# A change to a kernel

A Trainium2 kernel in raw Bass. Each change is traced through the code before it is run; then its result is given, and at the end why.

## The inputs

From the reference program:

~~~python
D_MODEL = 1024
BATCH = 1
SEQ = 128
DEPTH = 1
DEC_BATCH = 1
DEC_SEQ = 512
PAST_LEN = 128
GRID_W = 64
SSD_EXPAND = 2
SSD_D_INNER = SSD_EXPAND * D_MODEL
SSD_HEADDIM = 64
SSD_HEADS = SSD_D_INNER // SSD_HEADDIM
SSD_GROUPS = 8
D_STATE = 128
CONV_W = 5
CHUNK = 128
XBC_DIM = SSD_D_INNER + 2 * SSD_GROUPS * D_STATE
N_HEADS = 16
N_KV_HEADS = 4
HEAD_DIM = D_MODEL // N_HEADS
Q_BLOCK = 128
ROPE_THETA = 10000.0
N_KEYS = 128
N_EXPERTS = N_KEYS * N_KEYS
PEER_HEADS = 8
PEER_TOPK = 16
PEER_DQ = 256
TOK_BLOCK = 128
EPS = 1e-6
IN_SIZES = (SSD_D_INNER, XBC_DIM, SSD_HEADS, SSD_HEADS, N_HEADS * HEAD_DIM,
            N_KV_HEADS * HEAD_DIM, N_KV_HEADS * HEAD_DIM, D_MODEL, D_MODEL)
IN_DIM = SSD_D_INNER + XBC_DIM + 2 * SSD_HEADS + N_HEADS * HEAD_DIM + 2 * N_KV_HEADS * HEAD_DIM + 2 * D_MODEL
kernel_name = "hybrid_ssd_gqa_peer_diffusion_step"
~~~

## The kernel

This version passes the check below. Parts that the changes do not touch are left out, as marked.

~~~python
from contextlib import ExitStack
import concourse.bass as bass
from concourse import mybir
F32 = mybir.dt.float32
F32R = mybir.dt.float32r
U32 = mybir.dt.uint32
BF16 = mybir.dt.bfloat16
ALU = mybir.AluOpType
ACT = mybir.ActivationFunctionType
AX = mybir.AxisListType
P = 128
D = 1024
KD = D // P
T = 640
NT = T // P
TH = T // 2
EPS = 1e-6
UC = 256
HEADS, HP, NS, GROUPS = 32, 64, 128, 8
HPG = HEADS // GROUPS
DI = HEADS * HP
NH, NKV, HD = 16, 4, 64
PAST = 128
PH, TOPK, NKEYS = 8, 16, 128
SLOTS = PH * TOPK
NTS = 2
TS = NTS * P
TD = T - TS
NTD = NT - NTS
RING = 8
CW = 5
# ... lines 32 to 62 left out
        self.nc, self.K = nc, K
    def load(self, sp, n, slot):
        K = self.K
# ... lines 66 to 70 left out
        K = self.K
# ... lines 72 to 76 left out
        K = self.K
# ... lines 78 to 87 left out
def phase_modulate(nc, K, ctx):
    S = Stream(nc, K)
    sem = K.phase_semaphores(ctx)
    sb = lambda n, s, d=F32: ctx.enter_context(nc.sbuf_tensor(n, s, d))
    qt, kt = K.QT[:, :, :].rearrange("p k t -> p (k t)"), K.KT[:, :, :].rearrange("p k t -> p (k t)")
# ... lines 93 to 103 left out
    row = sb("m_row", [P, 2 * UC])
# ... lines 105 to 116 left out
    with nc.Block() as block:
# ... lines 118 to 146 left out
        def _(act):
# ... lines 148 to 158 left out
            for t in range(NT):
                for h in range(2):
                    act.wait_ge(xT_done, 2 * t + h + 1)
                    nc.scalar.activation(xT[:, 4 * h:4 * h + 4, t * P:(t + 1) * P], ps_x[t % 3][h][:, :, :], ACT.Copy).then_inc(xT_ev, 1)
            act.wait_ge(ada_used, 2)
            nc.scalar.activation(row[:, :], ps_row[:, :], ACT.Copy).then_inc(row_done, 1)
            act.wait_ge(dtw_in, 16)
            nc.scalar.activation(K.whi[1][:, 0:KD * 64], dtw[:, :], ACT.Copy).then_inc(dtw_hi, 1)
            act.wait_ge(xT_ev, 2 * NT)
            act.wait_ge(scale_done, 4)
            for kd in range(KD):
                for g, cols in ((group(0), slice(0, P)), (group(1), slice(P, T))):
                    nc.scalar.activation(xT[:, kd, cols], xT[:, kd, cols], ACT.Identity, scale=K.mul1[:, kd, g:g + 1],
                                         bias=K.add1[:, kd, g:g + 1]).then_inc(hf_done, 1)
# ... lines 173 to 175 left out
            for h in range(2):
                nc.scalar.activation(dtT[0:64, h * TH:(h + 1) * TH], ps_x[0][h][:, :, :].rearrange("p a c -> p (a c)")[0:64, 0:TH], ACT.Copy).then_inc(dt_ev, 1)
        @block.vector
        def _(dve):
# ... lines 180 to 188 left out
            nc.vector.reciprocal(rstd[:, :], rstd[:, :]).then_inc(rstd_done, 1)
# ... lines 190 to 214 left out
            def transposes(t):
                pe.wait_ge(xn_done, t + 1)
                for h in range(2):
                    if t >= 3:
                        pe.wait_ge(xT_ev, 2 * (t - 3) + h + 1)
                    for k in range(4):
                        kd = 4 * h + k
                        mm = nc.tensor.transpose(ps_x[t % 3][h][:, k, :], xt[:, t, kd * P:(kd + 1) * P], K.ident[:, :])
                    mm.then_inc(xT_done, 1)
# ... lines 224 to 250 left out
def phase_tokens(nc, K, ctx):
    S = Stream(nc, K)
    sem = K.phase_semaphores(ctx)
    sb = lambda n, s, d=F32: ctx.enter_context(nc.sbuf_tensor(n, s, d))
    PAIRS = N_TOK // 2
    QH, KH = 8, NKV
    PARTS = (3, 4, 2, 5)
# ... lines 258 to 261 left out
    ps_t = [ctx.enter_context(nc.psum_tensor(f"t_pt{i}", [P, 4, P], F32)) for i in range(2)]
    ps_cum = [ps_t[i][:, :, :].rearrange("p a c -> p (a c)")[:, 0:3 * NT * HEADS].rearrange("p (r x) -> p r x", r=3) for i in range(2)]
    ada = [sb(f"t_ada{j}", [P, KD * UC]) for j in range(4)]
    bias = sb("dt_bias", [P, 64]); nega = sb("nega", [P, 64])
# ... lines 266 to 275 left out
    row = sb("q_row", [P, 2 * UC]); b_row = sb("q_brow", [P, 2 * UC])
# ... lines 277 to 301 left out
    with nc.Block() as block:
        @block.sync
        def _(sp):
            def ada_load(b):
                if b:
                    sp.wait_ge(ada_used, b)
                for j in range(4):
                    sp.dma_start(ada[j][:, :], K.w_ada[4 * PARTS[b] + j]).then_inc(ada_in[j], 16)
            sp.dma_start(bias[:, 0:32], bc(K.dt_bias_f)).then_inc(par_in, 16)
            sp.dma_start(bias[:, 32:64], bc(K.dt_bias_b)).then_inc(par_in, 16)
# ... lines 312 to 318 left out
            sp.dma_start(K.vals[:, NT, :], K.cache_v).then_inc(cv_in, 16)
# ... lines 320 to 338 left out
            sp.dma_start(K.out_new_v, K.vals[:, 0, :]).then_inc(v_out, 16)
# ... lines 340 to 358 left out
        def _(act):
            def square(i, t):
# ... lines 361 to 363 left out
                if i == 2:
                    nc.scalar.activation(K.vals[:, t, :], ps[t][:, n:2 * UC], ACT.Copy).then_inc(v_done, 1)
# ... lines 366 to 370 left out
            def evacuate(g):
                n = turn[g]
                act.wait_ge(tr_done, n + 1)
                if g == 0:
                    out = K.KT[:, :, T:T + PAST]
                else:
                    i, t = (g - 1) // NT, (g - 1) % NT
                    cols = slice(t * P, (t + 1) * P)
                    out = K.QT[:, 4 * i:4 * i + 4, cols] if i < 2 else K.KT[:, :, cols]
                nc.scalar.activation(out, ps_t[n % 2][:, :, :], ACT.Copy).then_inc(tr_ev, 1)
            act.wait_ge(par_in, 64)
            nc.scalar.activation(nega[:, :], nega[:, :], ACT.Exp).then_inc(na_done, 1)
            act.wait_ge(ax_done, 1)
            nc.scalar.activation(ex[:, :, :], ax[:, :, :], ACT.Exp, scale=-1.0).then_inc(ex_done, 1)
# ... lines 385 to 387 left out
            for j in range(2):
                nc.scalar.activation(K.decay[:, 3 * j:3 * j + 3, :], ps_cum[j], ACT.Exp).then_inc(cum_exp, 1)
            S.hi(act, 2, 0)
            for i in range(PAIRS):
# ... lines 392 to 403 left out
                if i == 0:
                    act.wait_ge(ada_used, 2)
                    nc.scalar.activation(row[:, :], ps_row[:, :], ACT.Copy).then_inc(row_ev, 1)
# ... lines 407 to 417 left out
        def _(dve):
            k = [0]
            def link(ins):
                k[0] += 1
                ins.then_inc(chain, 1)
                dve.wait_ge(chain, k[0])
            heads = lambda ap: ap.rearrange("p (h d) -> p h d", d=HD)
            def normed(i, t):
# ... lines 426 to 458 left out
                for f, (j, op) in enumerate(((0, ALU.subtract), (1, ALU.add))):
                    link(nc.vector.tensor_tensor(t1[:, 0:n], a, tab(0, j), ALU.mult))
                    link(nc.vector.tensor_tensor(t2[:, 0:n], b, tab(1, 1 - j), ALU.mult))
                    last = nc.vector.tensor_tensor(qo[:, :, :, f, :], t1[:, 0:n], t2[:, 0:n], op)
# ... lines 463 to 497 left out
            for i in range(PAIRS):
# ... lines 499 to 502 left out
                if i == 0:
                    dve.wait_ge(small, 32)
                    dve.wait_ge(tr_done, turn[COLS] + 1)
                    for b in range(2):
                        nc.vector.tensor_tensor(modc[:, 8 * b:8 * b + 8, :].rearrange("p (j h) c -> p j h c", h=2),
                                                ps_t[turn[COLS] % 2][:, 2 * b:2 * b + 2, :].rearrange("p h (j x) -> p j h x", j=4)[:, :, :, 0:2],
# ... lines 509 to 522 left out
        def _(pe):
            def rows(b):
# ... lines 525 to 531 left out
            def transposes(g):
                n = turn[g]
                if g == 0:
                    pe.wait_ge(ck_done, 2)
                elif g == COLS:
                    pe.wait_ge(row_ev, 1)
                else:
                    pe.wait_ge(src_done, g)
                if n >= 2:
                    pe.wait_ge(tr_ev, n - 1)
                for j in range(4):
                    if g == 0:
                        src = ckd[:, j, :, :].rearrange("p c d -> p (c d)")
                    else:
                        src = (row if g == COLS else qr[g % 3])[:, j * P:(j + 1) * P]
                    mm = nc.tensor.transpose(ps_t[n % 2][:, j, :], src, K.ident[:, :])
                mm.then_inc(tr_done, 1)
            def unit(u):
# ... lines 550 to 552 left out
                for t in range(NT):
                    if s == 0 and i:
                        pe.wait_ge(x_read, NT * (i - 1) + t + 1)
                    tc = slice(t * P, (t + 1) * P)
# ... lines 557 to 565 left out
            for t in range(NT):
                mm = nc.tensor.transpose(ps_dt[:, t, :], dtT[0:64, t * P:(t + 1) * P], K.ident[0:64, 0:64])
# ... lines 568 to 570 left out
            for j, tris in enumerate(((K.tri_le, K.tri_gt, K.ones), (K.tri_ge, K.tri_lt, K.ones))):
                for r, tri in enumerate(tris):
# ... lines 573 to 576 left out
            rows(0)
            pe.wait_ge(cum_exp, 2)
            unit(1)
            rows(1)
            unit(2)
            unit(3)
            pe.wait_ge(row_ev, 1)
            rows(2)
            unit(4)
            unit(5)
            rows(3)
            for g in tail:
                transposes(g)
def phase_attention(nc, K, ctx):
    S = Stream(nc, K)
# ... lines 592 to 634 stand in the diff
            sp.dma_start(cw[:, :, :], K.conv_w_cols).then_inc(par_in, 16)
            sp.dma_start(cb[:, :], K.conv_b_cols).then_inc(par_in, 16)
            for g in range(GROUPS):
                S.load(sp, U_SSD + 2 * g + 3, 1)
                S.load(sp, U_SSD + 2 * g + 4, 0)
                sp.wait_ge(silu_done, g + 1)
                sp.dma_start(K.xc_dram[g], xc[g % 2][:, :, :].rearrange("p m t -> p (m t)")).then_inc(xc_out[g % 2], 16)
            for s in range(2):
                sp.wait_ge(xc_out[s], 16 * GROUPS // 2)
        @block.gpsimd
        def _(pool):
            nc.gpsimd.memset(cin[:, :, :], 0.0).then_inc(zero, 1)
# ... lines 647 to 684 stand in the diff
                m, half = p // 2, p % 2
                u = m // 2
                if p % 4 == 0:
                    S.ready(pe, U_SSD + u)
                if half == 0 and m:
                    pe.wait_ge(cin_done, m)
                wh, wl = (x[u % 2][:, :].rearrange("p (k c) -> p k c", k=KD) for x in (K.whi, K.wlo))
                ah, al = K.hT
                cols = slice((m % 2) * P, (m % 2 + 1) * P)
                for k in range(4 * half, 4 * half + 4):
                    for lhs, rhs, f, l in ((wh, ah, k == 0, False), (wh, al, False, False), (wl, ah, False, k == KD - 1)):
                        for h in range(2):
# ... lines 697 to 729 stand in the diff
                if w == 0:
                    dve.wait_ge(cin_done, m + 1)
                    if r == 0 and g >= 2:
                        dve.wait_ge(xc_out[g % 2], 16 * (g // 2))
                    nc.vector.tensor_scalar(out, taps[:, 0:WC], cw[:, tile, 0:1], cb[:, tile:tile + 1], ALU.mult, ALU.add).then_inc(cv, 1)
                else:
# ... lines 736 to 770 stand in the diff
                    act.sem_inc(K.hilo_free, 1)
                if m >= 2:
                    act.wait_ge(conv_done, m - 1)
                nc.scalar.activation(cin[:, m % 2, PAD:PAD + P], ps_p[:, 0, 0:P], ACT.Copy)
                nc.scalar.activation(cin[:, m % 2, 2 * PAD + P:2 * PAD + TH], ps_p[:, 0, P:TH], ACT.Copy)
                nc.scalar.activation(cin[:, m % 2, 2 * PAD + TH:2 * PAD + T], ps_p[:, 1, 0:TH], ACT.Copy).then_inc(cin_done, 1)
            def silu(g):
# ... lines 778 to 794 stand in the diff
                    S.hi(act, U_SSD + HI_AT[j] + 2, HI_AT[j] % 2)
def phase_attn_out(nc, K, ctx):
    S = Stream(nc, K)
    sem = K.phase_semaphores(ctx)
    sb = lambda n, s, d=F32: ctx.enter_context(nc.sbuf_tensor(n, s, d))
    oT = [sb(f"g_oT{i}", [P, KD, T], F32R) for i in range(2)]
    yb = [sb(f"g_yb{i}", [P, 4, TH]) for i in range(2)]
    ps = [[ctx.enter_context(nc.psum_tensor(f"g_ps{s}{i}", [P, TH], F32)) for i in range(4)] for s in range(2)]
    oh_done = sem("g_oh"); ol_done = sem("g_ol"); mm_done = sem("g_mm"); ev_done = sem("g_ev")
    out_done = [sem("g_out0"), sem("g_out1")]
    with nc.Block() as block:
        @block.sync
        def _(sp):
            for i in range(N_AT):
                S.load(sp, U_AT + i + 3, (i + 1) % 2)
# ... lines 810 to 815 left out
        def _(pe):
            for i in range(N_AT):
# ... lines 818 to 822 left out
                for m in range(2):
                    for k in range(KD):
                        if i == 0 and m == 0 and k % 2 == 0:
                            pe.wait_ge(ol_done, k // 2 + 1)
                        cols = slice(m * P, (m + 1) * P)
                        for lhs, rhs, f, l in ((wh, oT[0], k == 0, False), (wh, oT[1], False, False), (wl, oT[0], False, k == KD - 1)):
                            for h in range(2):
                                mm = nc.tensor.matmul(ps[s][2 * m + h][:, :], lhs[:, k, cols], rhs[:, k, h * TH:(h + 1) * TH],
# ... lines 831 to 834 left out
        def _(act):
            for q in range(4):
                nc.scalar.activation(oT[0][:, 2 * q:2 * q + 2, :], K.QT[:, 2 * q:2 * q + 2, :], ACT.Copy).then_inc(oh_done, 1)
            for i in range(N_AT):
# ... lines 839 to 841 left out
                for b in range(4):
                    nc.scalar.activation(yb[i % 2][:, b, :], ps[i % 2][b][:, :], ACT.Copy).then_inc(ev_done, 1)
                S.hi(act, U_AT + i + 2, i % 2)
        @block.vector
        def _(dve):
            for q in range(4):
                dve.wait_ge(oh_done, q + 1)
                nc.vector.tensor_tensor(oT[1][:, 2 * q:2 * q + 2, :], K.QT[:, 2 * q:2 * q + 2, :],
# ... lines 850 to 852 left out
def phase_ssd(nc, K, ctx):
    S = Stream(nc, K)
    sem = K.phase_semaphores(ctx)
    sb = lambda n, s, d=F32: ctx.enter_context(nc.sbuf_tensor(n, s, d))
    pb = lambda n, s: ctx.enter_context(nc.psum_tensor(n, s, F32))
    XW = HPG * HP
    STEPS = GROUPS * NT
    ORDER = [4, 3, 2, 1, 0]
    SLOTQ = STEPS + NT + 1
# ... lines 862 to 867 left out
    pv = [sb(f"s_pv{i}", [P, 4, 2, XW]) for i in range(2)]
# ... lines 869 to 874 left out
    M = [sb(f"s_M{i}", [P, HPG, P]) for i in range(2)]
    t3 = sb("s_t3", [P, 2, XW]); xd = [sb(f"s_xd{i}", [P, XW]) for i in range(2)]
    dsk = sb("s_dsk", [P, HEADS])
    zst = [sb(f"s_zst{i}", [P, NT, UC]) for i in range(2)]; gst = [sb(f"s_gst{i}", [P, 2, TH]) for i in range(2)]
# ... lines 879 to 898 left out
    def pieces_by(q):
        return 0 if q < 0 else min(len(PIECES), (q + 1) * len(PIECES) // (STEPS + 2))
    def pieces_of(q):
        return PIECES[pieces_by(q - 1):pieces_by(q)]
    def last_pieces(q):
        return [u for u, i in pieces_of(q) if i == (NT - 1 if u % 2 == 0 else 3)]
    def split_point(items):
# ... lines 906 to 911 left out
    with nc.Block() as block:
        @block.sync
        def _(sp):
# ... lines 915 to 922 left out
            def load_states(g):
                if g >= 2:
                    sp.wait_ge(y_mm, NT * (g - 1))
                sp.dma_start(pv[g % 2][:, 0, 0, :], K.state_f[:, 4 * g:4 * g + HPG, :].rearrange("p h d -> p (h d)")).then_inc(pv_in[g % 2], 16)
                sp.dma_start(pv[g % 2][:, 3, 1, :], K.state_b[:, 4 * g:4 * g + HPG, :].rearrange("p h d -> p (h d)")).then_inc(pv_in[g % 2], 16)
# ... lines 928 to 962 left out
            sp.wait_ge(s_out, GROUPS * 32)
            for c in range(NT):
                sp.wait_ge(y_out[c], GROUPS * 16)
            for s in range(2):
                sp.wait_ge(g_out[s], GROUPS * 16)
        @block.gpsimd
        def _(pool):
# ... lines 970 to 972 left out
            def build_rT(b):
# ... lines 974 to 976 left out
                at = 4 * g
                for r, part in ((0, dAh[:, c, at:at + HPG].bitcast(F32)), (1, K.dtA[:, c, at:at + HPG])):
                    ins = nc.gpsimd.tensor_tensor(rT[:, 0, r], per_head(part, P), K.tri_le[:, :].unsqueeze(1).to_broadcast([P, HPG, P]), ALU.mult)
                ins.then_inc(rT_done, 1)
# ... lines 981 to 1022 left out
        def _(pe):
            def transposes(a):
                g, c = a // NT, ORDER[a % NT]
                if a % NT == 0:
                    pe.wait_ge(xx_in[g % 2], 16 * (g // 2 + 1))
                    pe.wait_ge(bc_in[g % 3], 16 * (g // 3 + 1))
                if a:
                    pe.wait_ge(xb_done, a)
                if a >= NT:
                    pe.wait_ge(ml_done, a - NT + 1)
                for m in range(3):
                    src = xx[g % 2][:, m, :] if m < 2 else bc[g % 3][:, 0, :]
                    mm = nc.tensor.transpose(ps_tr[:, m * P:(m + 1) * P], src[:, c0(c):c0(c) + P], K.ident[:, :])
                mm.then_inc(tr_mm, 1)
# ... lines 1037 to 1042 left out
            def between(b):
# ... lines 1044 to 1046 left out
                pe.wait_ge(xb_done, min(b + NT, STEPS))
# ... lines 1048 to 1073 left out
            def piece(u, i):
                s = u % 2
                if i == 0:
                    S.ready(pe, U_ZG + u)
                wh, wl = (x[s][:, :].rearrange("p (k c) -> p k c", k=KD) for x in (K.whi, K.wlo))
                if s == 0:
                    n, tc = u // 2 * NT + i, slice(i * P, (i + 1) * P)
                    if n:
                        pe.wait_ge(z_copied, n)
                    for k in range(KD):
                        mm = mm3(nc, ps_z[:, :], (K.hT[0][:, k, tc], K.hT[1][:, k, tc]), (wh[:, k, :], wl[:, k, :]),
                                 k == 0, k == KD - 1)
                    mm.then_inc(z_mm, 1)
                else:
                    m, half = i // 2, i % 2
                    n = u // 2 * 2 + m
                    if half == 0 and n:
                        pe.wait_ge(g_copied, n)
                    cols = slice(m * P, (m + 1) * P)
                    for k in range(4 * half, 4 * half + 4):
                        for lhs, rhs, first, last in ((wh, K.hT[0], k == 0, False), (wh, K.hT[1], False, False),
                                                      (wl, K.hT[0], False, k == KD - 1)):
                            for h in range(2):
                                mm = nc.tensor.matmul(ps_g[:, h, 0:TH], lhs[:, k, cols], rhs[:, k, h * TH:(h + 1) * TH],
                                                      start=first, stop=last)
                    if half:
                        mm.then_inc(g_mm, 1)
# ... lines 1101 to 1116 left out
        def _(act):
            nc.scalar.activation(dAh[:, :, :], K.dtA[:, :, :], ACT.Copy).then_inc(dA_hi, 1)
            nc.scalar.activation(gtr[:, :], K.tri_gt[:, :], ACT.Copy).then_inc(masks_r, 1)
            nc.scalar.activation(ltr[:, :], K.tri_lt[:, :], ACT.Copy).then_inc(masks_r, 1)
            act.wait_ge(dA_lo, 1)
            def token_major(a):
# ... lines 1123 to 1127 left out
                nc.scalar.activation(xb[g % 2][:, c, :], ps_tr, ACT.Copy).then_inc(xb_done, 1)
            def chunk_states(a):
# ... lines 1130 to 1137 left out
                nc.scalar.activation(st[:, ORDER[k]], ps_st[:, :, :], ACT.Copy).then_inc(st_done, 1)
            def backward_rT(b):
                g, c = b // NT, b % NT
                for r, part in ((0, dAh[:, :, :].bitcast(F32)), (1, K.dtA)):
                    for h in range(HPG):
                        at = 4 * g + HEADS + h
                        ins = nc.scalar.activation(rT[:, 1, r, h, :], K.tri_ge[:, :], ACT.Copy, scale=part[:, c, at:at + 1])
                ins.then_inc(rTb_done, 1)
            def exps(b):
# ... lines 1147 to 1149 left out
                nc.scalar.activation(M[b % 2][:, :, :], ps_T[:, :, :], ACT.Exp).then_inc(E_done, 1)
            def evacuate(u, i):
                if u % 2 == 0:
                    n = u // 2 * NT + i
                    act.wait_ge(z_mm, n + 1)
                    z = zst[u // 2 % 2]
                    if u >= 4:
                        f = n - 2 * NT
                        act.wait_ge(sq_done, f + 1)
                        act.wait_ge(y_out[i], 16 * (f // NT + 1))
                    nc.scalar.activation(z[:, i, :], ps_z[:, :], ACT.Copy).then_inc(z_copied, 1)
                    if i == NT - 1:
                        act.sem_inc(K.hilo_free, 1)
                        act.wait_ge(z_copied, n + 1)
                        nc.scalar.activation(z[:, :, :], z[:, :, :], ACT.Silu).then_inc(z_silu, 1)
                elif i % 2:
                    n = u // 2 * 2 + i // 2
                    act.wait_ge(g_mm, n + 1)
                    if n >= 2:
                        act.wait_ge(g_out[n % 2], 16 * (n // 2))
                    nc.scalar.activation(gst[n % 2][:, :, :], ps_g[:, :, 0:TH], ACT.Copy).then_inc(g_copied, 1)
                    if i == 3:
                        act.sem_inc(K.hilo_free, 1)
            def squares(f):
                g, c = f // NT, f % NT
                act.wait_ge(gz_done, f + 1)
                nc.scalar.activation(xd[f % 2][:, :], zst[g % 2][:, c, :], ACT.Square, accum_out=K.ssq[:, c, g:g + 1]).then_inc(sq_done, 1)
# ... lines 1177 to 1197 left out
        def _(dve):
            dve.wait_ge(dA_hi, 1)
            nc.vector.tensor_tensor(K.dtA[:, :, :], K.dtA[:, :, :], dAh[:, :, :].bitcast(F32), ALU.subtract).then_inc(dA_lo, 1)
            def weighted(a):
# ... lines 1202 to 1205 left out
                for d, row in ((0, 1), (1, 4)):
                    ins = nc.vector.tensor_tensor(heads(xs[a % 2][:, d, :]), heads(xb[g % 2][:, c, 0:XW]), per_head(decay(row, c, g), HP),
                                                  ALU.mult)
                ins.then_inc(xs_done, 1)
# ... lines 1210 to 1215 left out
            def mix(b):
                g, c = b // NT, b % NT
                dve.wait_ge(ml_done, b + 1)
                at = 4 * g + HEADS
                nc.vector.tensor_tensor(B[:, :, :], stu[:, :].unsqueeze(1).to_broadcast([P, HPG, P]),
                                        per_head(K.dt[:, c, at:at + HPG], P), ALU.mult).then_inc(B_done, 1)
# ... lines 1222 to 1227 left out
            def finish(f):
# ... lines 1229 to 1234 left out
                if c:
                    at = 4 * g + c * HEADS
# ... lines 1237 to 1261 left out
def phase_ssd_out(nc, K, ctx):
    S = Stream(nc, K)
    sem = K.phase_semaphores(ctx)
    sb = lambda n, s, d=F32: ctx.enter_context(nc.sbuf_tensor(n, s, d))
# ... lines 1266 to 1274 left out
    HALF = (slice(0, 3), slice(3, NT))
# ... lines 1276 to 1286 left out
    with nc.Block() as block:
        @block.sync
        def _(sp):
            def rows(g):
# ... lines 1291 to 1315 left out
        def _(pe):
# ... lines 1317 to 1326 left out
            def transposes(k):
                g = k // 2
                pe.wait_ge(y_in[g % 3], 16 * (g // 3 + 1))
                if k >= 2:
                    pe.wait_ge(lo_done, 2 * (k - 1))
                if k == 1:
                    pe.wait_ge(row_done, 2)
                for b in range(2):
                    for t in range(HALF[b].start, HALF[b].stop):
                        at = (t - HALF[b].start) * P
                        mm = nc.tensor.transpose(tr_bank(k, b)[:, at:at + P], y[g % 3][:, t, (k % 2) * P:(k % 2 + 1) * P], K.ident[:, :])
                    mm.then_inc(tr_done, 1)
# ... lines 1339 to 1349 left out
            for kk in range(NK):
                half = kk // KD
# ... lines 1352 to 1440 left out
def phase_mix_out(nc, K, ctx):
    S = Stream(nc, K)
    sem = K.phase_semaphores(ctx)
    sb = lambda n, s, d=F32: ctx.enter_context(nc.sbuf_tensor(n, s, d))
# ... lines 1445 to 1458 left out
    half = lambda t, h: 2 * t + h
    with nc.Block() as block:
# ... lines 1461 to 1473 left out
            def transposes(t):
                pe.wait_ge(xn_done, t + 1)
                for h in range(2):
                    n = half(t, h)
                    if n >= 3:
                        pe.wait_ge(hf_done, 4 * (n - 2))
                    for k in range(4):
                        mm = nc.tensor.transpose(ps_x[n % 3][:, k, :], xn[t % 2][:, (4 * h + k) * P:(4 * h + k + 1) * P], K.ident[:, :])
                    mm.then_inc(tr_done, 1)
# ... lines 1483 to 1501 left out
        def _(act):
# ... lines 1503 to 1510 left out
            def modulated(t):
                for h in range(2):
                    n = half(t, h)
                    act.wait_ge(tr_done, n + 1)
                    for k in range(4):
                        kd = 4 * h + k
                        nc.scalar.activation(hf(t)[:, kd, :], ps_x[n % 3][:, k, :], ACT.Identity,
                                             scale=K.mul2[:, kd, group(t):group(t) + 1],
                                             bias=K.add2[:, kd, group(t):group(t) + 1]).then_inc(hf_done, 1)
# ... lines 1520 to 1580 left out
def phase_route(nc, K, ctx):
    S = Stream(nc, K)
    sem = K.phase_semaphores(ctx)
    sb = lambda n, s, d=F32: ctx.enter_context(nc.sbuf_tensor(n, s, d))
# ... lines 1585 to 1597 left out
    sm = sb("r_sm", [P, NT])
    slots = sb("r_slots", [P, 3, NT, SLOTS])
    PART = (slice(0, TS), slice(TS, T))
    BLOCKS = [(0, 1, 3, 8), (24, 4, 4, 4), (40, 8, 8, 1), (48, 0, 1, 16)]
# ... lines 1602 to 1605 left out
    ps_u = [ctx.enter_context(nc.psum_tensor(f"r_pu{m}", [P, TD], F32)) for m in range(2)]
    ps_t = ps_u[1][:, :].rearrange("p (r c) -> p r c", r=3)
# ... lines 1608 to 1620 left out
    with nc.Block() as block:
# ... lines 1622 to 1644 left out
        def _(pe):
# ... lines 1646 to 1657 left out
            def scores(h, s):
                pe.wait_ge(q_done, 4 * h + 4)
                if not (isinstance(h, int) and h == 0):
                    pe.wait_ge(sc_done, 3 * h)
                for t in range(NT):
                    for c in range(2):
                        mm = nc.tensor.matmul(ps_k[t // 2][:, t % 2, c, :], q[s][:, c, t * P:(t + 1) * P],
                                              keys[:, bass.ds(2 * h + c, 1), :].rearrange("p o k -> p (o k)"), start=True, stop=True)
                mm.then_inc(sc_mm, 1)
# ... lines 1667 to 1750 left out
        def _(dve):
# ... lines 1752 to 1764 left out
            def search(h, s):
                dve.wait_ge(sc_done, 3 * h + 3)
                top16([(sc[s][:, t, c, :], v16[:, t, c, :], i16[:, t, c, :]) for t in range(NT) for c in range(2)])
                for at, a0, na, nb in BLOCKS:
                    ins = nc.vector.tensor_tensor(cand[:, :, at:at + na * nb].rearrange("p t (a b) -> p t a b", a=na),
# ... lines 1770 to 1828 left out
def phase_gates(nc, K, ctx):
    sem = K.phase_semaphores(ctx)
    sb = lambda n, s, d=F32: ctx.enter_context(nc.sbuf_tensor(n, s, d))
    TB, Q, HOT = 64, 8, 3
    STEPS, BLOCKS = TB // Q, TD // TB
# ... lines 1834 to 1845 left out
    with nc.Block() as block:
        @block.sync
        def _(sp):
            for b in range(BLOCKS):
                sp.wait_ge(ev_done, 2 * STEPS * (b + 1))
                if b < G_PAIRED:
                    rows = K.g_pairs[:, :, b].rearrange("n j i t -> j n (i t)")
# ... lines 1853 to 1856 left out
        def _(dve):
# ... lines 1858 to 1860 left out
            for g in range(ALL):
# ... lines 1862 to 1864 left out
                key = lambda r: K.slotsT[:, r, Q * g:Q * (g + 1)].unsqueeze(2).to_broadcast([P, Q, P])
# ... lines 1866 to 1895 left out
        def _(act):
            nc.scalar.activation(identr[:, :], K.ident[:, :], ACT.Copy).then_inc(id_done, 1)
            for g in range(ALL):
# ... lines 1899 to 1901 left out
                for h in range(2):
                    act.wait_ge(mm_done, 2 * g + h + 1)
                    at = Q * i + Q // 2 * h
# ... lines 1905 to 1910 left out
def phase_experts(nc, K, ctx):
    sem = K.phase_semaphores(ctx)
    sb = lambda n, s, d=F32: ctx.enter_context(nc.sbuf_tensor(n, s, d))
    TB = 64
    CYCLE, LEAD = 6, 4
    PART = (0, 3, 6, 8, 10, 12)
    R = N_PLAIN
    early_of = lambda r: ((r - LEAD) // CYCLE, (r - LEAD) % CYCLE) if LEAD <= r < R - LEAD else None
    COUNT = [4 if early_of(r) is None else (5, 5, 5, 4, 5, 4)[early_of(r)[1]] for r in range(R)]
    FIRST = [sum(COUNT[:r]) for r in range(R)]
    OUTS = [(t, d) for t in range(NTD) for d in range(2)]
    G = [sb(f"p_g{i}", [P, TD // TB, 2, TB]) for i in range(2)]
# ... lines 1923 to 1948 left out
    with nc.Block() as block:
# ... lines 1950 to 2021 left out
        def _(pe):
# ... lines 2023 to 2035 left out
            def output(r):
                s, slot = r % 2, slot_of(v_unit(r))
                pe.wait_ge(K.w_lo_done, v_unit(r) + 1)
                pe.wait_ge(wl_done, r + 1)
                first, last = r == 0, r == R - 1
                vh, vl = (x[slot][:, :].rearrange("p (c d) -> p c d", c=2) for x in (K.whi, K.wlo))
                for o, (t, d) in enumerate(OUTS):
                    tc, dc = slice(t * P, (t + 1) * P), slice(d * 512, (d + 1) * 512)
                    for c in range(2):
                        nc.tensor.matmul(ps_y[o][:, :], Wh[s][:, c, tc], vh[:, c, dc], start=first and c == 0, stop=False)
                        nc.tensor.matmul(ps_y[o][:, :], Wh[s][:, c, tc], vl[:, c, dc], start=False, stop=False)
                        mm = nc.tensor.matmul(ps_y[o][:, :], Wl[s][:, c, tc], vh[:, c, dc], start=False, stop=last and c == 1)
                mm.then_inc(y_mm, 1)
# ... lines 2049 to 2065 left out
        def _(act):
# ... lines 2067 to 2081 left out
            def slot_gelu(r, part):
                at = 8 * (r % 2)
# ... lines 2084 to 2114 left out
        def _(dve):
# ... lines 2116 to 2122 left out
            def gated(n, a):
                dve.wait_ge(g_in[n % 2], 32 * (n // 2 + 1))
                for c in range(2):
                    rows = a[:, c, :].rearrange("p (b t) -> p b t", t=TB)
                    ins = nc.vector.tensor_tensor(rows, rows, G[n % 2][:, :, c, :], ALU.mult)
# ... lines 2128 to 2139 left out
            def dot(r, j):
                k = FIRST[r] + j
                b, t, at = k % RING, k // SLOTS, 8 * (r % 2) + j
# ... lines 2143 to 2145 left out
            def slot_weight(r, part):
                a, b = (0, COUNT[r] - 2) if part == 0 else (COUNT[r] - 2, COUNT[r])
                at, k = 8 * (r % 2), FIRST[r] + a
# ... lines 2149 to 2152 left out
            def take(r, j):
                k = FIRST[r] + j
                b, t, at = k % RING, k // SLOTS, 8 * (r % 2) + j
# ... lines 2156 to 2158 left out
            for r in range(R):
                first = COUNT[r] - 2
# ... lines 2161 to 2214 left out
    K.sems = []
# ... lines 2216 to 2222 left out
    K.phase_semaphores, K.pool_dma = phase_semaphores, pool_dma
# ... lines 2224 to 2230 left out
def build(nc, K):
    ctx = ExitStack()
    with ctx:
        sb = lambda n, s, d=F32: ctx.enter_context(nc.sbuf_tensor(n, s, d))
        sem = lambda n: ctx.enter_context(nc.semaphore(n))
        K.raw = [sb(f"w_raw{i}", [P, 8 * UC]) for i in range(2)]
        K.whi = [sb(f"w_hi{i}", [P, 8 * UC], F32R) for i in range(2)]
        K.wlo = [sb(f"w_lo{i}", [P, 8 * UC], F32R) for i in range(2)]
        K.w_loaded = [sem("w_loaded0"), sem("w_loaded1")]
        K.pool_dma_sems = [sem(f"pool_dma{i}") for i in range(NT + 7)]
        K.w_hi_done, K.w_lo_done, K.hilo_free = (sem(n) for n in ("w_hi_done", "w_lo_done", "hilo_free"))
        K.ident, K.ones, K.iota = sb("ident", [P, P]), sb("ones", [P, P]), sb("iota", [P, P])
        K.tri_le, K.tri_gt, K.tri_ge, K.tri_lt = (sb(n, [P, P]) for n in ("tri_le", "tri_gt", "tri_ge", "tri_lt"))
        K.mul1, K.add1, K.mul2, K.add2 = (sb(n, [P, KD, 2]) for n in ("mul1", "add1", "mul2", "add2"))
        K.silu_c = sb("silu_c", [P, KD, 2])
        K.ssq = sb("ssd_ssq", [P, NT, GROUPS])
        K.dt, K.dtA = sb("dt", [P, NT, 64]), sb("dtA", [P, NT, 64])
        K.decay = sb("decay", [P, 6, NT * HEADS])
        with ExitStack() as h_ctx:
            K.hT = [h_ctx.enter_context(nc.sbuf_tensor(f"hT{i}", [P, KD, T], F32R)) for i in range(2)]
            with ExitStack() as o:
                K.QT = o.enter_context(nc.sbuf_tensor("QT", [P, KD, T], F32))
                with ExitStack() as kv:
                    K.KT = kv.enter_context(nc.sbuf_tensor("KT", [P, NKV, T + PAST], F32))
                    K.vals = kv.enter_context(nc.sbuf_tensor("vals", [P, NT + 1, NKV * HD], F32))
# ... lines 2256 to 2259 left out
        K.so_free = sem("so_free")
        K.merged = sb("merged", [P, KD, T])
# ... lines 2262 to 2264 left out
        K.h2D = [sb(f"h2D{i}", [P, KD, TD], F32R) for i in range(2)]
        flat = K.merged[:, :, :].rearrange("p k t -> p (k t)")
        K.hrow, K.ysum = (flat[:, i * NTS * D:(i + 1) * NTS * D].rearrange("p (t d) -> p t d", t=NTS) for i in range(2))
        K.sidx, K.sgate = (flat[:, 4 * D + i * NTS * SLOTS:4 * D + (i + 1) * NTS * SLOTS].bitcast(d).rearrange("p (t s) -> p t s", t=NTS)
                           for i, d in enumerate((U32, F32)))
        K.g_out = [sem("g_out0"), sem("g_out1")]
        K.gathered = [sem(f"gathered{b}") for b in range(RING)]
        with ExitStack() as s:
# ... lines 2273 to 2275 left out
            K.slotsT = s.enter_context(nc.sbuf_tensor("slotsT", [P, 3, TD], F32))
# ... lines 2277 to 2291 left out
    at = pack_units(a["w_attn_out"][0])
# ... lines 2293 to 2329 left out
    K = Shared()
# ... lines 2331 to 2338 left out
        setattr(K, name, nc.dram_tensor(name, shape, F32, kind="Internal").ap())
# ... lines 2340 to 2345 left out
~~~

## The check

Each version is built for the chip and then run in the instruction-level simulator with its race detector on. The run must end, and the outputs must be finite and agree with the reference within bounds. A version can fail by a data race, a semaphore race, a deadlock, NaN or inf, wrong values, a read of memory that it has not written, or a refusal by the build. The simulator fills memory that was never written with NaN and refuses most reads of bytes that still belong to an earlier tile.

## Change 1, to the kernel above

~~~diff
--- before.py
+++ after.py
@@ -592,43 +592,35 @@
     sem = K.phase_semaphores(ctx)
     sb = lambda n, s, d=F32: ctx.enter_context(nc.sbuf_tensor(n, s, d))
     SCALE = float(HD) ** -0.5
-    QTS = ((0, 1, 2), (3, 4))
-    STEPS = [(2 * hp + e, qt) for hp in range(NH // 2) for half in range(2) for e in range(2) for qt in QTS[half]]
+    STEPS = [(hp, qt) for hp in range(NH // 2) for qt in range(1, NT)]
     PARTS = [(hp, half) for hp in range(NH // 2) for half in range(2)]
-    BEGIN = {2 * NT * hp + 6 * half: i for i, (hp, half) in enumerate(PARTS)}
-    END = {2 * NT * hp + (9 if half else 5): i for i, (hp, half) in enumerate(PARTS)}
-    HI_AT = {min(10 * (u // 2) + (8 if u % 2 == 0 else 11), 81): u for u in range(16)}
-    LO_AT = {min(10 * (u // 2) + (9 if u % 2 == 0 else 15), 82): u for u in range(16)}
-    TAPS = {4: 3, 5: 2, 6: 3, 7: 2, 8: 3, 9: 2, 11: 3, 12: 2}
-    SILU_AT = {min(10 * g + 14, 81): g for g in range(GROUPS)}
-    part_of = lambda j: 2 * (STEPS[j][0] // 2) + (STEPS[j][1] > 2)
+    BEGIN = {4 * hp + 2 * half: i for i, (hp, half) in enumerate(PARTS)}
+    END = {4 * hp + 2 * half + 1: i for i, (hp, half) in enumerate(PARTS)}
     J = len(STEPS)
-    KW = TH
-    prob = [sb(f"a_p{i}", [P, 2 * KW]) for i in range(2)]
+    M = 4 * GROUPS
+    HI_AT = {2 * u + 2: u for u in range(16)}
+    LO_AT = {2 * u + 3: u for u in range(16)}
+    SILU_AT = {4 * g + 5: g for g in range(GROUPS)}
+    TAPS = (3, 2)
+    KW = T
+    part_of = lambda j: 2 * STEPS[j][0] + (STEPS[j][1] > 2)
+    first = lambda j: STEPS[j][1] == 1
+    prob = [sb(f"a_p{i}", [P, 2, KW]) for i in range(2)]; prob0 = sb("a_pfirst", [P, 2, P])
     PT = [sb(f"a_pT{i}", [P, 2, NT, 2 * P]) for i in range(2)]; PT0 = sb("a_pTfirst", [P, 2, P])
-    nb = sb("a_nb", [P, J]); nmax = sb("a_nmax", [P, J]); sm = sb("a_sum", [P, J]); rc = sb("a_rc", [P, J])
-    ps_s = ctx.enter_context(nc.psum_tensor("a_ps", [P, 2, 512], F32))
-    ps_t = ctx.enter_context(nc.psum_tensor("a_pst", [P, 8, P], F32))
-    ps_o = ctx.enter_context(nc.psum_tensor("a_pso", [P, 2, 512], F32))
+    nb = sb("a_nb", [P, J, 2, 2]); nmax = sb("a_nmax", [P, J, 2, 2]); sm = sb("a_sum", [P, J, 2, 2]); rc = sb("a_rc", [P, J, 2, 2])
+    ps_s = ctx.enter_context(nc.psum_tensor("a_ps", [P, 2, 2 * 512], F32))
+    ps_t = ctx.enter_context(nc.psum_tensor("a_pst", [P, 4, P], F32))
+    ps_o = ctx.enter_context(nc.psum_tensor("a_pso", [P, 512], F32))
     sc_done = sem("a_sc"); mx_done = sem("a_mx"); nb_done = sem("a_nb"); exp_done = sem("a_exp"); rc_done = sem("a_rc")
     pn_done = sem("a_pn"); pT_done = sem("a_pT"); ptev = sem("a_ptev"); pv_done = sem("a_pv"); oev = sem("a_oev")
-    M = 4 * GROUPS
     cin = sb("c_in", [P, 2, WI])
     xc = [sb(f"c_xc{i}", [P, 4, WC]) for i in range(2)]
     cw = sb("c_w", [P, 32, CW]); cb = sb("c_b", [P, 32])
     ps_p = ctx.enter_context(nc.psum_tensor("c_pp", [P, 2, 512], F32))
     par_in = sem("c_par"); zero = sem("c_zero"); pj_mm = sem("c_pj"); cin_done = sem("c_cin_done"); cv = sem("c_cv")
     conv_done = sem("c_conv"); silu_done = sem("c_silu"); xc_out = [sem("c_out0"), sem("c_out1")]
-    def scores(j):
-        return ps_s[:, :, 0:KW] if STEPS[j][1] else ps_s[:, 0, 0:P]
-    def probs(j):
-        return prob[j % 2][:, :].rearrange("p (a c) -> p a c", a=2) if STEPS[j][1] else prob[j % 2][:, 0:P]
-    def pieces_by(j):
-        return sum(1 for _, qt in STEPS[:j + 1] if qt) if j >= 0 else 0
-    def projected_by(j):
-        return pieces_by(j) // 2 if j >= 0 else 0
-    def convolved_by(j):
-        return CW * M if j >= J else sum(n for c in range(GROUPS) for at, n in TAPS.items() if 10 * c + at <= j)
+    scores, scores0 = ps_s[:, :, 0:KW], ps_s[:, :, KW:KW + P]
+    last_turn, first_turn = ps_o[:, 3 * P:4 * P], ps_o[:, 2 * P:3 * P]
     with nc.Block() as block:
         @block.sync
         def _(sp):
@@ -647,38 +639,43 @@
         @block.tensor
         def _(pe):
             def qk(j):
-                h, qt = STEPS[j]
-                rows = slice(64 * (h % 2), 64 * (h % 2) + 64)
+                hp, qt = STEPS[j]
                 if j:
-                    pe.wait_ge(exp_done, j)
-                q = K.QT[rows, h // 2, qt * P:(qt + 1) * P]
-                if qt == 0:
-                    mm = nc.tensor.matmul(ps_s[:, 0, 0:P], q, K.KT[rows, h // 4, 0:P], start=True, stop=True)
-                else:
-                    for a in range(2):
-                        mm = nc.tensor.matmul(ps_s[:, a, 0:KW], q, K.KT[rows, h // 4, P + a * KW:P + (a + 1) * KW],
-                                              start=True, stop=True)
-                mm.then_inc(sc_done, 1)
-            def transposes(j):
-                pe.wait_ge(pn_done, j + 1)
-                if j:
-                    pe.wait_ge(ptev, j)
-                for kt in range(NT if STEPS[j][1] else 1):
-                    mm = nc.tensor.transpose(ps_t[:, kt, :], prob[j % 2][:, kt * P:(kt + 1) * P], K.ident[:, :])
+                    pe.wait_ge(exp_done, 2 * j)
+                def score(e, at, n, q_tile, key):
+                    rows = slice(64 * e, 64 * e + 64)
+                    return nc.tensor.matmul(ps_s[:, e, at:at + n], K.QT[rows, hp, q_tile * P:(q_tile + 1) * P],
+                                            K.KT[rows, hp // 2, key:key + n], start=True, stop=True)
+                for e in range(2):
+                    score(e, 0, 512, qt, P)
+                if first(j):
+                    for e in range(2):
+                        score(e, KW, P, 0, 0)
+                for e in range(2):
+                    score(e, 512, P, qt, P + 512).then_inc(sc_done, 1)
+            def transposes(j, e):
+                n = 2 * j + e
+                pe.wait_ge(pn_done, n + 1)
+                if n:
+                    pe.wait_ge(ptev, n)
+                if j >= 2 and e == 0:
+                    pe.wait_ge(oev, j // 2)
+                for kt in range(NT):
+                    mm = nc.tensor.transpose(ps_t[:, kt, :] if kt < 4 else last_turn, prob[j % 2][:, e, kt * P:(kt + 1) * P], K.ident[:, :])
+                if first(j):
+                    mm = nc.tensor.transpose(first_turn, prob0[:, e, :], K.ident[:, :])
                 mm.then_inc(pT_done, 1)
             def pv(i):
                 hp, half = PARTS[i]
                 kv = slice((hp // 2) * HD, (hp // 2 + 1) * HD)
                 rows = [slice(64 * e, 64 * e + 64) for e in range(2)]
-                pe.wait_ge(ptev, 2 * NT * hp + (10 if half else 6))
-                if i >= 2:
-                    pe.wait_ge(oev, i - 1)
+                pe.wait_ge(ptev, 2 * (4 * hp + 2 * half + 2))
                 if half == 0:
                     for e in range(2):
-                        nc.tensor.matmul(ps_o[rows[e], i % 2, 2 * P:3 * P], K.vals[:, 0, kv], PT0[:, e, :], start=True, stop=True)
+                        nc.tensor.matmul(ps_o[rows[e], 2 * P:3 * P], K.vals[:, 0, kv], PT0[:, e, :], start=True, stop=True)
                 for kt in range(NT):
                     for e in range(2):
-                        mm = nc.tensor.matmul(ps_o[rows[e], i % 2, 0:2 * P], K.vals[:, kt + 1, kv], PT[i % 2][:, e, kt, :],
+                        mm = nc.tensor.matmul(ps_o[rows[e], 0:2 * P], K.vals[:, kt + 1, kv], PT[i % 2][:, e, kt, :],
                                               start=(kt == 0), stop=(kt == NT - 1))
                 mm.then_inc(pv_done, 1)
             def piece(p):
@@ -697,33 +694,48 @@
                             mm = nc.tensor.matmul(ps_p[:, h, 0:TH], lhs[:, k, cols], rhs[:, k, h * TH:(h + 1) * TH], start=f, stop=l)
                 if half:
                     mm.then_inc(pj_mm, 1)
-            for j in range(J + 2):
+            for j in range(J + 1):
                 if j < J:
                     qk(j)
-                if j - 2 in END:
-                    pv(END[j - 2])
-                if 1 <= j <= J:
-                    transposes(j - 1)
+                if j:
+                    transposes(j - 1, 0)
                 if j < J:
-                    for p in range(pieces_by(j - 1), pieces_by(j)):
-                        piece(p)
+                    piece(2 * j)
+                if j:
+                    transposes(j - 1, 1)
+                if j < J:
+                    piece(2 * j + 1)
+                if j - 1 in END:
+                    pv(END[j - 1])
         @block.vector
         def _(dve):
             dve.wait_ge(par_in, 32)
-            def normalise(j):
-                dve.wait_ge(exp_done, j + 1)
-                nc.vector.reciprocal(rc[:, j:j + 1], sm[:, j:j + 1]).then_inc(rc_done, 1)
-                dve.wait_ge(rc_done, j + 1)
-                nc.vector.tensor_scalar(probs(j), probs(j), rc[:, j:j + 1], None, ALU.mult).then_inc(pn_done, 1)
+            def maxima(j):
+                dve.wait_ge(sc_done, 2 * j + 2)
+                ins = nc.vector.tensor_reduce(nmax[:, j, :, 0], scores, axis=AX.X, op=ALU.max, negate=True)
+                if first(j):
+                    ins = nc.vector.tensor_reduce(nmax[:, j, :, 1], scores0, axis=AX.X, op=ALU.max, negate=True)
+                ins.then_inc(mx_done, 1)
+                dve.wait_ge(mx_done, j + 1)
+                n = 2 if first(j) else 1
+                nc.vector.tensor_scalar(nb[:, j, :, 0:n], nmax[:, j, :, 0:n], SCALE, None, ALU.mult).then_inc(nb_done, 1)
+            def normalise(j, e):
+                dve.wait_ge(exp_done, 2 * j + e + 1)
+                n = 2 if first(j) else 1
+                nc.vector.reciprocal(rc[:, j, e, 0:n], sm[:, j, e, 0:n]).then_inc(rc_done, 1)
+                dve.wait_ge(rc_done, 2 * j + e + 1)
+                ins = nc.vector.tensor_scalar(prob[j % 2][:, e, :], prob[j % 2][:, e, :], rc[:, j, e, 0:1], None, ALU.mult)
+                if first(j):
+                    ins = nc.vector.tensor_scalar(prob0[:, e, :], prob0[:, e, :], rc[:, j, e, 1:2], None, ALU.mult)
+                ins.then_inc(pn_done, 1)
             def output(i):
                 hp, half = PARTS[i]
                 dve.wait_ge(pv_done, i + 1)
                 if half == 0:
-                    nc.vector.tensor_copy(K.QT[:, hp, 0:P], ps_o[:, i % 2, 2 * P:3 * P])
+                    nc.vector.tensor_copy(K.QT[:, hp, 0:P], ps_o[:, 2 * P:3 * P])
                 at = P + 2 * P * half
-                nc.vector.tensor_copy(K.QT[:, hp, at:at + 2 * P], ps_o[:, i % 2, 0:2 * P]).then_inc(oev, 1)
-            def convolve(i):
-                m, w = i // 5, i % 5
+                nc.vector.tensor_copy(K.QT[:, hp, at:at + 2 * P], ps_o[:, 0:2 * P]).then_inc(oev, 1)
+            def convolve(m, w):
                 g, r = m // 4, m % 4
                 tile = 2 * g + r if r < 2 else g + (16 if r == 2 else 24)
                 out, taps = xc[g % 2][:, r, :], cin[:, m % 2, :]
@@ -736,35 +748,46 @@
                     dve.wait_ge(cv, 4 * m + w)
                     nc.vector.scalar_tensor_tensor(out, taps[:, w:w + WC], cw[:, tile, w:w + 1], out, ALU.mult,
                                                    ALU.add).then_inc(cv if w < CW - 1 else conv_done, 1)
-            for j in range(J + 3):
+            for j in range(J + 2):
+                if j - 2 in END:
+                    output(END[j - 2])
                 if j < J:
-                    dve.wait_ge(sc_done, j + 1)
-                    nc.vector.tensor_reduce(nmax[:, j:j + 1], scores(j), axis=AX.XY if STEPS[j][1] else AX.X, op=ALU.max,
-                                            negate=True).then_inc(mx_done, 1)
-                    dve.wait_ge(mx_done, j + 1)
-                    nc.vector.tensor_scalar(nb[:, j:j + 1], nmax[:, j:j + 1], SCALE, None, ALU.mult).then_inc(nb_done, 1)
-                for i in range(convolved_by(j - 1), convolved_by(j)):
-                    convolve(i)
+                    maxima(j)
+                if 1 <= j <= J:
+                    for w in range(TAPS[0]):
+                        convolve(j - 1, w)
                 if j < J:
-                    normalise(j)
-                if j - 3 in END:
-                    output(END[j - 3])
+                    normalise(j, 0)
+                    normalise(j, 1)
                 if j in LO_AT:
                     S.lo(dve, U_SSD + LO_AT[j] + 2, LO_AT[j] % 2)
+                if 1 <= j <= J:
+                    for w in range(TAPS[0], CW):
+                        convolve(j - 1, w)
         @block.scalar
         def _(act):
             act.wait_ge(zero, 1)
-            def evacuate(j):
-                h, qt = STEPS[j]
-                act.wait_ge(pT_done, j + 1)
+            def exponentials(j, e):
+                act.wait_ge(nb_done, j + 1)
+                if j >= 2:
+                    act.wait_ge(pT_done, 2 * (j - 2) + e + 1)
+                ins = nc.scalar.activation(prob[j % 2][:, e, :], scores[:, e, :], ACT.Exp, bias=nb[:, j, e, 0:1], scale=SCALE,
+                                           accum_out=sm[:, j, e, 0:1])
+                if first(j):
+                    ins = nc.scalar.activation(prob0[:, e, :], scores0[:, e, :], ACT.Exp, bias=nb[:, j, e, 1:2], scale=SCALE,
+                                               accum_out=sm[:, j, e, 1:2])
+                ins.then_inc(exp_done, 1)
+            def evacuate(j, e):
+                qt = STEPS[j][1]
+                act.wait_ge(pT_done, 2 * j + e + 1)
                 i = part_of(j)
                 if j in BEGIN and i >= 2:
                     act.wait_ge(pv_done, i - 1)
-                if qt:
-                    at = P * ((qt - 1) % 2)
-                    nc.scalar.activation(PT[i % 2][:, h % 2, :, at:at + P], ps_t[:, 0:NT, :], ACT.Copy).then_inc(ptev, 1)
-                else:
-                    nc.scalar.activation(PT0[:, h % 2, :], ps_t[:, 0, :], ACT.Copy).then_inc(ptev, 1)
+                at = P * ((qt - 1) % 2)
+                nc.scalar.activation(PT[i % 2][:, e, 0:4, at:at + P], ps_t[:, :, :], ACT.Copy)
+                if first(j):
+                    nc.scalar.activation(PT0[:, e, :], first_turn, ACT.Copy)
+                nc.scalar.activation(PT[i % 2][:, e, 4, at:at + P], last_turn, ACT.Copy).then_inc(ptev, 1)
             def conv_input(m):
                 act.wait_ge(pj_mm, m + 1)
                 if m % 2:
@@ -778,17 +801,14 @@
                 act.wait_ge(conv_done, 4 * g + 4)
                 nc.scalar.activation(xc[g % 2][:, :, :], xc[g % 2][:, :, :], ACT.Silu).then_inc(silu_done, 1)
             for j in range(J + 2):
+                if 1 <= j <= J:
+                    conv_input(j - 1)
+                    evacuate(j - 1, 0)
                 if j < J:
-                    act.wait_ge(nb_done, j + 1)
-                    if j >= 2:
-                        act.wait_ge(pT_done, j - 1)
-                    nc.scalar.activation(probs(j), scores(j), ACT.Exp, bias=nb[:, j:j + 1], scale=SCALE,
-                                         accum_out=sm[:, j:j + 1]).then_inc(exp_done, 1)
+                    exponentials(j, 0)
+                    exponentials(j, 1)
                 if 1 <= j <= J:
-                    evacuate(j - 1)
-                if j < J:
-                    for m in range(projected_by(j - 1), projected_by(j)):
-                        conv_input(m)
+                    evacuate(j - 1, 1)
                 if j in SILU_AT:
                     silu(SILU_AT[j])
                 if j in HI_AT:
~~~

### Trace

1. Hunk by hunk.
- Setup: STEPS becomes (hp, qt) with qt 1..4, so J = 32. `prob` gains an e dimension, `prob0` is new, and the statistics become [P, J, 2, 2]. PSUM is reshaped: `ps_s` [P,2,1024], `ps_t` [P,4,P], `ps_o` [P,512]. `last_turn` and `first_turn` are columns 384:512 and 256:384 of `ps_o`.
- PE helpers: `qk` scores both heads plus tile 0. `transposes(j, e)` also writes `ps_o`. `pv` uses one `ps_o` bank.
- PE loop: J + 1 trips, two pieces a step.
- Vector: `maxima`, `normalise(j, e)`, `output`, `convolve(m, w)`, loop J + 2.
- Scalar: `exponentials(j, e)`, `evacuate(j, e)`, loop J + 2. New HI_AT, LO_AT and SILU_AT.

2. PSUM space. `ps_s` takes 8 KiB = 4 banks, `ps_t` 1, `ps_o` 1, `ps_p` 2: eight, equal to the former 2+2+2+2.
For SBUF, growth is 5120 (`prob`) + 1024 (`prob0`) + 768 (statistics) = 6912 bytes. Printed residents: weights 49152, hT 40960, QT 20480, KT 12288, vals 6144, small ones about 10.5 KB. The phase adds PT 20480, PT0 1024, prob 11264, statistics 2048, and xc, cin and tables near 26.5 KB. The total is near 201 KB against about 213 KB usable. WI and WC are in unprinted lines, but the margin is over 10 KB, so no refusal is seen.

3. Do the score matmuls respect banks? For head e, `score(e, 0, 512, ...)` fills bank 2e exactly. Columns 512:640 and 640:768 lie in bank 2e+1. No matmul crosses a bank.
Tile 0 is written at 640 with start=True, then 512:640 with start=True in the same bank. Does the second start damage the first? The Trainium skill's PSUM page says the flag clears written bits over the bank and leaves data. Neither group accumulates further, so the tile-0 scores survive.
Heads 0 and 1 are different row tiles (partitions 0:64 and 64:128). The page warns against two row tiles in one bank; here they use banks 0-1 and 2-3, which are disjoint.

4. Are keys and heads right? KW = 640; keys 128:640 and 640:768 of KT's 768 columns. Probability block kt pairs with `K.vals[:, kt + 1, kv]`, tokens 128(kt+1), up to index 5 of 6. Tile 0 uses key 0:128 and `vals[:, 0]`. Old h // 4 with h = 2hp+e equals hp // 2. The mapping holds.

5. Score buffer reuse. `qk(j)` waits exp_done >= 2j; `exponentials` increments once per e, on its last activation. For j = 1 the value 2 means both heads, and tile 0, are read.
DVE reads precede the exps: `maxima` waits sc_done >= 2j+2. The second `score(e, 512, ...)` increment is issued after every other score, and matmuls complete in program order. The mx_done increment is on the last reduce, nb waits for it, and ACT waits nb_done >= j+1. So no DVE read meets an ACT read of these banks. The order is closed by that chain.

6. Statistics shapes. Reducing [P,2,640] along X gives [P,2], matching `nmax[:, j, :, 0]`. When not first, n = 1, so index 1 is neither written nor read. `sm[:, j, e, 0:n]` is written by accum_out before exp_done; the reciprocal waits 2j+e+1. The scaling waits rc_done 2j+e+1: j = 0 gives 1, 2; j = 31 gives 63, 64. No unwritten element is read.

7. Is single `prob0` overwritten too early? It is written at j = 0, 4, ..., 28. At j = 4 ACT waits pT_done >= 2·2+e+1 = 5+e, while transposes(0, e) gave 1+e. Safe. `prob[j % 2]` slice e likewise needs 2(j-2)+e+1, exactly transposes(j-2, e).

8. The single `ps_o` bank is the main suspicion: transposes, PV and two readers share it.
END is j = 2i+1. `pv(i)` runs at the end of PE trip 2i+2, after transposes(2i+1, 1). It waits ptev >= 2(4hp+2half+2) = 4i+4, all evacuations through step 2i+1, so ACT has finished with `last_turn` and `first_turn`.
The next writer is transposes(2i+2, 0), with `pe.wait_ge(oev, j // 2)` = i+1: output(i) is complete. For i = 0 that is j = 2, oev >= 1; for the last, j = 30 waits 15.
Then (2i+2, 1) and step 2i+3 follow in PE order. Each transposes call waits ptev >= n, so ACT has read both banks.
DVE's output(i) against ACT's evacuate(2i+2, 0): the latter waits pT_done of transposes that waited oev. No two engines meet in this bank.
Can a transpose cut an accumulation? All of `pv`'s matmuls are issued consecutively, and e = 0 and e = 1 write different quadrants. The tile-0 PV group ends before the main start flag at kt 0. The sums stand.

9. PT and PT0. evacuate at BEGIN j = 2i waits pv_done >= i-1, so pv(i-2), the earlier user of the slot, is done. PT0 is rewritten at i = 2hp+2, waiting for 2hp+1 PVs, which covers pv(2hp). Column offsets: qt 1, 2, 3, 4 give 0, 128, 0, 128. Step 4hp+2 is BEGIN of half 1.
ptev rides on the third copy; ScalarE is strict FIFO per the Trainium skill's PSUM page, so earlier copies are covered.

10. QT is overwritten by its outputs. output(2hp) writes 0:384 after all reads of tiles 0..2 of hp (PE steps 4hp, 4hp+1, before the PV). Later qk reads 384:640. Disjoint.

11. Could the engines block one another? Middle trip j = 8.
- PE: qk(8) needs exp_done 16 (ACT trip 7). transposes(7, 0) needs pn_done 15 and ptev 14, both from trip 7. piece(16) needs cin_done 8, from conv_input(7) at the head of ACT trip 8, which needs pj_mm 8 (PE trip 7) and conv_done 6 (DVE trip 6). transposes(7, 1) needs ptev 15, evacuate(7, 0). pv(3) needs ptev 16: evacuate(7, 1), after exponentials(8), needing maxima(8) and so qk(8).
- DVE: convolve(7) needs cin_done 8. output(3) is in trip 9, after PE trip 8.
No cycle. First trip: j = 0 only scores and projects. Last: PE trip 32 ends with pv(15), DVE trip 33 runs output(15), ACT trip 32 evacuates step 31.

12. Weight stream and silu. Unit u serves m = 2u, 2u+1. ACT trip 2u+2 runs conv_input(2u+1), whose branch releases hilo_free, then S.hi of unit u+2; S.lo comes in DVE trip 2u+3, and S.ready for u+2 in PE trip 2u+4. u = 15 lands at 32 and 33, inside range 34. silu(g) at 4g+5 needs conv_done 4g+4, produced in DVE trip 4g+4; g = 7 is trip 33. The xc_out wait at DVE trip 4g+1 needs silu(g-2), ACT trip 4g-3. SP's load of unit 2g+3 follows silu(g-1) at trip 4g+1 and is needed at trip 4g+4. The bodies of S.load and S.hi are left out; with waits for the preceding conversion, nothing circular appears.

13. Convolution split. w 0..2 then 3..4 with cv >= 4m+w: cv counts four per m, conv_done one. `cin` reuse waits conv_done >= m-1. The counts agree.

14. Weighing. No fault was found. The riskiest new access is the transposes into `ps_o` beside the PV output, closed by `pe.wait_ge(oev, j // 2)` together with the ptev wait in `pv`. Remaining doubt lies in the unprinted Stream helpers and sizes. The forecast is that it passes.

Verdict before the run: it passes the check (chance of passing: 88 in 100).

### Result

The version passed the check. It also gave the right result on a Trainium2 chip.

## Why change 1 passed

A near version failed with a data race:

~~~text
PsumBankConflict: PSUM bank conflict (core 0): PE WRITE(a_ps) and the earlier PE WRITE(a_ps) both use PSUM bank 1, partitions 0-31, and nothing orders them: the earlier instruction is PE instruction #1084 and engine PE is only synchronized with PE instructions through #1083. PSUM collision: two Tensor Engine matmuls from different row tiles (stationary operands at SBUF partitions 0 and 64, tiling mode 64x128) write the same PSUM bank quadrant (partitions 0-127 and 0-127) without ordering. The PE array runs different row tiles of one tiling mode concurrently; on trn2 this is NRT error 1004 (PSUM_COLLISION) at 4 or more fp32 columns per matmul and silently wrong sums at 1-2 columns.
[cut]
~~~

From that version to this one (the hunks that bear on the fault; 6 others are left out):

~~~diff
--- before.py
+++ after.py
@@ -609,6 +609,6 @@
     PT = [sb(f"a_pT{i}", [P, 2, NT, 2 * P]) for i in range(2)]; PT0 = sb("a_pTfirst", [P, 2, P])
     nb = sb("a_nb", [P, J, 2, 2]); nmax = sb("a_nmax", [P, J, 2, 2]); sm = sb("a_sum", [P, J, 2, 2]); rc = sb("a_rc", [P, J, 2, 2])
-    ps_s = ctx.enter_context(nc.psum_tensor("a_ps", [P, 3 * 512], F32))
-    ps_t = ctx.enter_context(nc.psum_tensor("a_pst", [P, 8, P], F32))
+    ps_s = ctx.enter_context(nc.psum_tensor("a_ps", [P, 2, 2 * 512], F32))
+    ps_t = ctx.enter_context(nc.psum_tensor("a_pst", [P, 4, P], F32))
     ps_o = ctx.enter_context(nc.psum_tensor("a_pso", [P, 512], F32))
     sc_done = sem("a_sc"); mx_done = sem("a_mx"); nb_done = sem("a_nb"); exp_done = sem("a_exp"); rc_done = sem("a_rc")
@@ -620,6 +620,6 @@
     par_in = sem("c_par"); zero = sem("c_zero"); pj_mm = sem("c_pj"); cin_done = sem("c_cin_done"); cv = sem("c_cv")
     conv_done = sem("c_conv"); silu_done = sem("c_silu"); xc_out = [sem("c_out0"), sem("c_out1")]
-    scores = ps_s[:, 0:2 * KW].rearrange("p (e c) -> p e c", e=2)
-    scores0 = ps_s[:, 2 * KW:2 * KW + 2 * P].rearrange("p (e c) -> p e c", e=2)
+    scores, scores0 = ps_s[:, :, 0:KW], ps_s[:, :, KW:KW + P]
+    last_turn, first_turn = ps_o[:, 3 * P:4 * P], ps_o[:, 2 * P:3 * P]
     with nc.Block() as block:
         @block.sync
@@ -645,17 +645,13 @@
                 def score(e, at, n, q_tile, key):
                     rows = slice(64 * e, 64 * e + 64)
-                    return nc.tensor.matmul(ps_s[:, at:at + n], K.QT[rows, hp, q_tile * P:(q_tile + 1) * P],
+                    return nc.tensor.matmul(ps_s[:, e, at:at + n], K.QT[rows, hp, q_tile * P:(q_tile + 1) * P],
                                             K.KT[rows, hp // 2, key:key + n], start=True, stop=True)
-                score(0, 512, P, qt, P + 512)
-                score(1, 1024, 2 * P, qt, P + 384)
-                last0 = score(0, 0, 512, qt, P)
+                for e in range(2):
+                    score(e, 0, 512, qt, P)
                 if first(j):
-                    score(1, 2 * KW + P, P, 0, 0)
-                last1 = score(1, KW, 384, qt, P)
-                if first(j):
-                    last0.then_inc(sc_done, 1)
-                    last0 = score(0, 2 * KW, P, 0, 0)
-                last0.then_inc(sc_done, 1)
-                last1.then_inc(sc_done, 1)
+                    for e in range(2):
+                        score(e, KW, P, 0, 0)
+                for e in range(2):
+                    score(e, 512, P, qt, P + 512).then_inc(sc_done, 1)
             def transposes(j, e):
                 n = 2 * j + e
~~~

The easiest place to break was the score PSUM. Heads 0 and 1 are different row tiles, from `rows = slice(64 * e, 64 * e + 64)`. The PSUM page says two TensorE writes from different row tiles must not overlap in one bank and quadrant. The message states the same rule and, as the page does, gives error 1004 at 4 or more fp32 columns.

The near version packed both heads into `[P, 3 * 512]`. In bank 1 (columns 512 to 1023), `score(0, 512, P, qt, P + 512)` wrote 512:640 for head 0, and `score(1, KW, 384, qt, P)` wrote 640:1024 for head 1. These are the only matmuls into that bank of the tensor; the message names `a_ps`, bank 1, the row tiles 0 and 64 and PE instruction #1084, but not the columns. Issue order on PE, even with other matmuls of the same tiling mode between, does not separate different row tiles of one tiling mode. Bank 2 was shared as well: head 1 at 1024:1280, head 0 at 1280:1408 on first steps.

This version gives each head two banks: `ps_s` is `[P, 2, 2 * 512]` and writes go to `ps_s[:, e, at:at + n]`. Head 0 uses banks 0 and 1 of the tensor, head 1 banks 2 and 3. Tile 0's scores sit at 640:768 of the same head's half, so they share a bank only with that head's own row tile.

The trace in hindsight. Step 3 decided it: it noted that the heads are "different row tiles" and placed them in "banks 0-1 and 2-3, which are disjoint", which rules out the near version's fault. Step 14 nevertheless ranked the `ps_o` sharing as the riskiest access.

Step 11 tried the middle trip 8, where the transposed step is 7, so the fresh `oev` wait was not walked. In trip 9, transposes(8, 0) wants `oev` 4. output(3) heads DVE trip 9, before maxima(9), and needs only pv(3) from PE trip 8, so there is no cycle.

Step 12 rested on the left-out Stream helpers, and step 2 on the unprinted WI and WC. The simulator pass settles those doubts for the build and the simulated run; the chip run separately gave the right result.

To carry over. When two heads become matmuls on different row tiles (SBUF partitions 0 and 64) in one step, list the PSUM bank of every output column range for each head, and check that no bank holds both without an ordering between them.
